# A change to a kernel

A Trainium2 kernel in Tile for eight cores. Each change is traced through the code before it is run; then its result is given, and at the end why.

## The inputs

From the reference program:

~~~python
D_MODEL = 1024
BATCH = 1
SEQ = 1024
DEPTH = 1
N_HEADS = 8
HEAD_DIM = 64
ATTN_WIDTH = N_HEADS * HEAD_DIM
IDX_HEADS = 8
IDX_DIM = 64
INDEX_TOPK_MAX = 256
CONV_WIDTH = 512
CONV_GROUPS = 8
CONV_K = 3
N_BRANCHES = 2
D_FF = 2816
FFN_CONV_K = 3
Q_BLOCK = 64
EPS = 1e-6
kernel_name = "hybrid_gated_dsa_shortconv_convffn"
SPLIT_SIZES = (
    ATTN_WIDTH,
    ATTN_WIDTH,
    ATTN_WIDTH,
    IDX_HEADS * IDX_DIM,
    IDX_DIM,
    IDX_HEADS,
    CONV_WIDTH,
    CONV_WIDTH,
    CONV_WIDTH,
    N_BRANCHES * D_MODEL,
)
IN_COLS = sum(SPLIT_SIZES)
_drawn_inputs = setup_float32
def setup_float32(seed: int = 0) -> dict:
    key = jax.random.key(0)
    ks = jax.random.split(key, 16)
    f32 = jnp.float32
    def nrm(k, shape, scale):
        return jax.random.normal(k, shape, f32) * scale
    return {
        "x": jax.random.normal(ks[0], (BATCH, SEQ, D_MODEL), f32),
        "norm_mix_g": 1.0 + nrm(ks[1], (DEPTH, D_MODEL), 0.02),
        "w_in": nrm(ks[2], (DEPTH, D_MODEL, IN_COLS), D_MODEL ** -0.5),
        "b_gate": nrm(ks[3], (DEPTH, N_BRANCHES * D_MODEL), 0.02),
        "w_attn_out": nrm(ks[4], (DEPTH, ATTN_WIDTH, D_MODEL), ATTN_WIDTH ** -0.5),
        "conv_w": nrm(ks[5], (DEPTH, CONV_K, CONV_WIDTH), CONV_K ** -0.5),
        "w_conv_out": nrm(ks[6], (DEPTH, CONV_WIDTH, D_MODEL), CONV_WIDTH ** -0.5),
        "w_o": nrm(ks[7], (DEPTH, D_MODEL, D_MODEL), D_MODEL ** -0.5),
        "norm_ffn_g": 1.0 + nrm(ks[8], (DEPTH, D_MODEL), 0.02),
        "w_up": nrm(ks[9], (DEPTH, D_MODEL, 2 * D_FF), D_MODEL ** -0.5),
        "ffn_conv_w": nrm(ks[10], (DEPTH, FFN_CONV_K, 2 * D_FF), FFN_CONV_K ** -0.5),
        "w_down": nrm(ks[11], (DEPTH, D_FF, D_MODEL), D_FF ** -0.5),
        "norm_final_g": 1.0 + nrm(ks[12], (D_MODEL,), 0.02),
    }
def setup_float32(seed=0):
    import zlib
    import numpy as np
    out = dict(_drawn_inputs(seed))
    spreads = {}
    factors = {'b_gate': 8.0, 'norm_ffn_g': 4.434, 'norm_final_g': 2.894}
    for name, (base, spread) in spreads.items():
        noise = np.random.default_rng([zlib.crc32(name.encode()), seed]).standard_normal(out[name].shape)
        drawn = base * np.exp(spread * noise) if base else spread * noise
        out[name] = __import__('jax').numpy.asarray(drawn.astype(out[name].dtype))
    for name, factor in factors.items():
        out[name] = (out[name] * factor).astype(out[name].dtype)
    return out
def setup_inputs():
    return {k: jnp.asarray(v).astype(jnp.bfloat16) for k, v in setup_float32(0).items()}
~~~

## The kernel

This version passes the check below. Parts that the changes do not touch are left out, as marked.

~~~python
import numpy as np
import ml_dtypes
import concourse.bass as bass
from concourse import mybir
from concourse.libnrt import PhysicalAddress
from concourse.kernels.custom_comms.operand import get_peer_info
BF = mybir.dt.bfloat16
F32 = mybir.dt.float32
ACTF = mybir.ActivationFunctionType
ALU = mybir.AluOpType
AX = mybir.AxisListType
P = 128
NC = 8
D = 1024
KT = 8
FL = 352
FD = [(0, 128), (128, 128), (256, 96)]
FT = [(0, 128, 128), (128, 128, 128), (256, 64, 128)]
EPS = 1e-6
NEG = -1e30
NI = 6
GROUPS = [list(range(8))]
def input_shard_spec():
    eight = ("core_a", "core_b", "hbm")
    return {
        "x": (None, eight, None),
        "w_down": (None, eight, None),
    }
def kernel(tc, ins, outs):
    nc = tc.nc
    bf16 = ml_dtypes.bfloat16
    pid = nc.partition_id()
    dep = mybir.DependencyInfo(mybir.DependencyClass.NoSync, mybir.DependencyReason.SCHED_ONLY)
    sdep = mybir.DependencyInfo(mybir.DependencyClass.Sync, mybir.DependencyReason.DATA)
    ident_d = nc.inline_tensor(np.eye(P, dtype=np.float32).astype(bf16), name="c_ident")
    cst = np.zeros((NC, P, 48), dtype=np.float32)
    pos = np.arange(P)[None, :] + P * np.arange(NC)[:, None]
    cst[:, :, 0] = pos
    cst[:, :, 1] = pos >= 256
    cst[:, :, 2] = np.where(pos >= 256, 0.0, -1e29)
    cst[:, :, 5] = (np.arange(P)[None, :] // 64) == (np.arange(NC)[:, None] % 2)
    cst[:, :, 8:16] = 2.0 * np.arange(1, 9) + 512.0
    cst[:, :, 15] = 1e9
# ... lines 44 to 49 left out
    cst_d = nc.inline_tensor(cst, name="c_tab")
    dmn = np.zeros((NC, P, 2, 64), dtype=np.float32)
    for c_ in range(NC):
        dmn[c_, np.arange(P), c_ % 2, np.arange(P) % 64] = 1.0
    dm_d = nc.inline_tensor(dmn.reshape(NC, P, P).astype(bf16), name="c_dup")
    w_in3 = ins["w_in"][0].rearrange("(k p) c -> p k c", p=P)
    wup3 = ins["w_up"][0].rearrange("(k p) c -> p k c", p=P)
    wo3 = ins["w_o"][0].rearrange("(k p) c -> p k c", p=P)
    x_d = ins["x"][0]
    with tc.sbuf_pool(name="sb", bufs=1) as sb:
        ikx = sb.tile([P, NC, P], BF, name="ikx")
        kv = sb.tile([P, NC, 1024], BF, name="kv")
        xg = sb.tile([P, NC, KT, P], BF, name="xg")
        rs0 = sb.tile([P, NC, 512], BF, name="rs0")
        rs1 = sb.tile([P, NC, 512], BF, name="rs1")
        og = kv[:]
        with tc.collective(replica_groups=GROUPS, shared_outs=[ikx[:], kv[:], xg[:], rs0[:], rs1[:]], sems=21) as cc:
            s_ik, s_xn, s_kv, s_gt, s_ga, s_r0, s_r1, s_r2, s_r3, *s_x = cc.sems
            s_xg, s_out = s_x[0:4], s_x[4:12]
            early_cm = tc.sbuf_pool(name="early", bufs=1)
# ... lines 70 to 72 left out
            def big(name):
                return ps.tile([P, 1024], F32, tag="m2", bufs=3, name=name)
            def one(shape, name, tag="f", dt=F32):
                return ps.tile(shape, dt, tag=tag, bufs=1, name=name)
            x_sb = sb.tile([P, D], BF, name="x_sb")
            nc.sync.dma_start(out=x_sb[:], in_=x_d[:, :])
            junk = sb.tile([P, D], BF, name="junk")
            zz = early.tile([P, 512], BF, name="zz", tag="g1")
            nc.vector.memset(zz[:], 0.0)
            warm = early.tile([P, 1], F32, name="warm")
            nc.vector.memset(warm[:], 1.0)
            nc.scalar.activation(warm[:], warm[:], ACTF.Sqrt)
            p_w = ps.tile([P, 512], F32, tag="m2", bufs=3, name="p_w")
            for i in range(5):
                nc.tensor.matmul(p_w[:], lhsT=zz[:, 0:128], rhs=zz[:], start=True, stop=True)
            gmix = early.tile([1, D], BF, name="gmix", tag="t2d")
            nc.sync.dma_start(out=gmix[:], in_=ins["norm_mix_g"][0:1, :])
            orow = early.tile([1, P], BF, name="orow")
            nc.vector.memset(orow[:], 1.0)
            p_gm = [ps.tile([P, 512], F32, tag="m2", bufs=3, name="p_gm") for c in range(2)]
            for c in range(2):
                mgm = nc.tensor.matmul(p_gm[c][:], lhsT=orow[:], rhs=gmix[:, c * 512:(c + 1) * 512], start=True, stop=True)
            wq = {}
            wki = early.tile([P, KT, 72], BF, name="wki")
            nc.sync.dma_start(out=wki[:], in_=w_in3[:, :, 2048:2120])
            ident = sb.tile([P, P], BF, name="ident")
            nc.sync.dma_start(out=ident[:], in_=ident_d[:, :])
            wA = early.tile([P, KT, 512], BF, name="wA", tag="wA")
            nc.sync.dma_start(out=wA[:, 0:4, :], in_=w_in3[:, 0:4, 1536:2048])
            nc.sync.dma_start(out=wA[:, 4:8, :], in_=w_in3[:, 4:8, 1536:2048])
            tab = sb.tile([P, 48], F32, name="tab")
            nc.sync.dma_start(out=tab[:], in_=cst_d[bass.ds(pid, 1), :, :].rearrange("o p f -> (o p) f"))
            wk = sb.tile([P, KT, 512], BF, name="w_k", tag="w", bufs=7)
            wq["k"] = wk
            nc.sync.dma_start(out=wk[:, 0:5, :], in_=w_in3[:, 0:5, 512:1024])
            vec = early.tile([P, P], BF, name="vec")
            nc.gpsimd.memset(vec[:], 0.0)
            nc.sync.dma_start(out=vec[0:2, :], in_=ins["b_gate"][0].rearrange("(h c) -> h c", h=2)[:, bass.ds(pid * P, P)])
            for half in range(2):
                nc.sync.dma_start(out=vec[2:5, 64 * half:64 * half + 64], in_=ins["conv_w"][0][:, bass.ds(pid * 64, 64)])
            dm = early.tile([P, P], BF, name="dm")
            nc.sync.dma_start(out=dm[:], in_=dm_d[bass.ds(pid, 1), :, :].rearrange("o p f -> (o p) f"))
            vec2 = early.tile([P, P], BF, name="vec2")
            nc.gpsimd.memset(vec2[:], 0.0)
            def wload(nm, src, shape=(P, KT, 512)):
                t = sb.tile(list(shape), BF, name="w_" + nm, tag="w", bufs=7)
                wq[nm] = t
                return nc.sync.dma_start(out=t[:], in_=src)
            kvm = early.tile([P, 1024], BF, name="kvm")
            gsend = early.tile([P, NC, 256], BF, name="gsend")
            gsend2 = early.tile([P, NC, 128], BF, name="gsend2")
            u = early.tile([P, 514], BF, name="u")
            nc.gpsimd.memset(u[0:64, 0:2], 0.0)
            keyrow = early.tile([P, 1024], F32, name="keyrow", tag="t4")
            nc.gpsimd.iota(keyrow[:], pattern=[[1, 1024]], base=0, channel_multiplier=0, allow_small_or_imprecise_dtypes=True)
            n1_add = []
            def rstd_of(src, nm, scale):
                ss = sb.tile([P, 2], F32, name=nm + "_ss")
                nc.scalar.activation(junk[:, 0:512], src[:, 0:512], ACTF.Square, scale=D ** -0.5, accum_out=ss[:, 0:1])
                nc.vector.tensor_tensor_reduce(junk[:, 512:1024], src[:, 512:1024], src[:, 512:1024], 1.0 / D, EPS, ALU.mult, ALU.add, ss[:, 1:2])
                m2 = sb.tile([P, 1], F32, name=nm + "_m2")
                n1_add.append(nc.vector.tensor_tensor(m2[:], ss[:, 0:1], ss[:, 1:2], op=ALU.add))
                rs = sb.tile([P, 1], F32, name=nm + "_rs")
                nc.scalar.activation(rs[:], m2[:], ACTF.Sqrt)
                return rs
            rs = rstd_of(x_sb, "n1", 1.0)
            for i in range(3):
                mm = nc.tensor.matmul(p_w[:], lhsT=zz[:, 0:128], rhs=zz[:], start=True, stop=True)
                tc.add_manual_dep(mm.ins, mgm.ins.name, dep, reason="after gain row")
            xg1 = early.tile([P, D], BF, name="xg1", tag="t2a")
            xn = early.tile([P, D], BF, name="xn", tag="t2b")
            for c in range(2):
                sl = slice(c * 512, (c + 1) * 512)
                mx = nc.vector.tensor_tensor(xg1[:, sl], x_sb[:, sl], p_gm[c][:], op=ALU.mult)
                if c == 0:
                    tc.add_manual_dep(mx.ins, n1_add[0].ins.name, dep, reason="after sum")
                    n1_rec = nc.vector.reciprocal(rs[:], rs[:])
                    tc.add_manual_dep(n1_rec.ins, mx.ins.name, dep, reason="after gain")
                else:
                    tc.add_manual_dep(mx.ins, n1_rec.ins.name, dep, reason="after reciprocal")
# ... lines 153 to 156 left out
            xT = early.tile([P, KT, P], BF, name="xT")
# ... lines 158 to 161 left out
            for i in range(2):
                mw = nc.tensor.matmul(p_w[:], lhsT=zz[:, 0:128], rhs=zz[:], start=True, stop=True)
                tc.add_manual_dep(mw.ins, mm.ins.name, dep, reason="after transposes")
            mxc = nc.scalar.copy(xT[:, 0:4, :], pt0[:])
            wex = early.tile([P, 1], F32, name="wex")
            nc.vector.memset(wex[:], 0.0)
            mwe = nc.scalar.activation(wex[:], wex[:], ACTF.Exp)
            tc.add_manual_dep(mwe.ins, mxc.ins.name, dep, reason="after transposes")
            nc.vector.tensor_copy(xT[:, 4:8, :], pt1[:])
            wik2 = early.tile([P, KT, P], BF, name="wik2", tag="t2c")
            nc.gpsimd.tensor_copy(wik2[:, :, 0:64], wki[:, :, 0:64])
            nc.gpsimd.tensor_copy(wik2[:, :, 64:128], wki[:, :, 0:64])
            ikm = early.tile([P, P], BF, name="ikm")
# ... lines 175 to 181 left out
            gate = early.tile([P, 1], F32, name="gate")
            gm = nc.gpsimd.memset(gate[:], 0.0)
            tc.add_manual_dep(gm.ins, trig.ins.name, dep, reason="after ik send")
            cc.wait_inc(s_ik, 16, acquire=[ikx[:]])
            cc.wait_inc(s_xn, 16, acquire=[xg[:]])
            def gated(d, g, why):
                tc.add_manual_dep(d.ins, g.ins.name, sdep, reason=why)
            gated(nc.sync.dma_start(out=wk[:, 5:8, :], in_=w_in3[:, 5:8, 512:1024]), gm, "behind ik send")
            wc = sb.tile([P, KT, 512], BF, name="w_c", tag="w", bufs=7)
# ... lines 191 to 207 left out
            iqT = early.tile([P, 4, P], BF, name="iqT")
            p_iq = ps.tile([P, 2, 4, P], F32, tag="m2", bufs=3, name="p_iq")
            for b in range(4):
                for k in range(KT):
                    mm = nc.tensor.matmul(p_iq[:, b // 2, b % 2, :], lhsT=wA[:, k, b * P:(b + 1) * P], rhs=xT[:, k, :], start=(k == 0), stop=(k == KT - 1))
                    if b == 0 and k == 0:
                        tc.add_manual_dep(mm.ins, mik.ins.name, dep, reason="after ik")
# ... lines 215 to 219 left out
            iw = early.tile([P, 8], BF, name="iw")
            nc.vector.tensor_scalar(iw[:], p_iw[:], (8 ** -0.5) * (64 ** -0.5), None, op0=ALU.mult)
            dg = early.tile([P, 8, P], BF, name="dg")
            for h0, n in ((0, 2), (2, 3), (5, 3)):
                dgi = nc.gpsimd.tensor_tensor(dg[:, h0:h0 + n, :], ident[:].rearrange("p (o f) -> p o f", o=1).broadcast_to([P, n, P]), iw[:, h0:h0 + n].rearrange("p (h o) -> p h o", o=1).broadcast_to([P, n, P]), op=ALU.mult)
            cbias = early.tile([P, 1024], BF, name="cbias")
            cbi = nc.gpsimd.tensor_scalar(cbias[:], keyrow[:], tab[:, 0:1], NEG, op0=ALU.is_gt, op1=ALU.mult)
            tc.add_manual_dep(cbi.ins, dgi.ins.name, dep, reason="after diag")
# ... lines 228 to 230 left out
            def inorder(mm):
                if prev:
                    tc.add_manual_dep(mm.ins, prev[-1].ins.name, dep, reason="in order")
                prev.append(mm)
                return mm
            def dots(j, cs):
                for h in (2 * j, 2 * j + 1):
                    if h not in rls:
                        rls[h] = early.tile([P, 1024], BF, name="rl", bufs=6)
# ... lines 240 to 248 left out
                for c in cs:
                    nc.scalar.activation(rls[2 * j][:, c * 512:(c + 1) * 512], p_ds[c][0], ACTF.Relu)
                    nc.vector.tensor_scalar(rls[2 * j + 1][:, c * 512:(c + 1) * 512], p_ds[c][1], 0.0, None, op0=ALU.max)
            def accum(j, cs=(0, 1)):
                for c in cs:
                    for h in (2 * j, 2 * j + 1):
                        mm = inorder(nc.tensor.matmul(p_sc[:, c * 512:(c + 1) * 512], lhsT=dg[:, h, :], rhs=rls[h][:, c * 512:(c + 1) * 512],
                                                      start=(h == 0), stop=(h == 7)))
                return mm
            with tc.high_priority():
# ... lines 259 to 269 left out
                S = early.tile([P, 1024], F32, name="S")
                Sp = early.tile([P, 1024], F32, name="Sp")
                jD = early.tile([P, 1024], BF, name="jD", tag="t2d")
                jA = early.tile([P, 1024], BF, name="jA")
                sm = early.tile([P, 64], F32, name="sm")
# ... lines 275 to 278 left out
                wt = early.tile([P, 32], F32, name="wt")
                wti = nc.gpsimd.tensor_scalar(wt[:], tab[:, 16:48], rng, 0.0, op0=ALU.mult, op1=ALU.add)
                T = early.tile([P, 2], F32, name="T", bufs=2)
                nc.vector.tensor_scalar(T[:], tab[:, 3:5], rng, mn, op0=ALU.mult, op1=ALU.add)
                spi = nc.gpsimd.tensor_tensor(Sp[:], S[:], mn.broadcast_to([P, 1024]), op=ALU.subtract)
                tc.add_manual_dep(spi.ins, wti.ins.name, dep, reason="after steps")
                hi = sm[:, 3:4]
                signs = []
                for i in range(NI):
                    cnt = early.tile([P, 4], F32, name="cnt", bufs=2)
# ... lines 289 to 291 left out
                    if i < NI - 1:
                        base = early.tile([P, 2], F32, name="base", bufs=2)
# ... lines 294 to 296 left out
                    if i < NI - 1:
                        T = early.tile([P, 2], F32, name="T", bufs=2)
# ... lines 299 to 302 left out
                M = early.tile([P, 1024], F32, name="M", tag="t4")
# ... lines 304 to 312 left out
                mb = early.tile([P, 1024], BF, name="mb", tag="t2a")
                nc.vector.tensor_scalar(mb[:], Sp[:], thr2, -NEG, op0=ALU.is_lt, op1=ALU.mult)
            p_k = one([P, 4, P], "p_k", "f")
            for b in range(4):
                for k in range(KT):
                    mm = nc.tensor.matmul(p_k[:, b, :], lhsT=wq["k"][:, k, b * P:(b + 1) * P], rhs=xT[:, k, :], start=(k == 0), stop=(k == KT - 1))
                    if b == 0 and k == 0:
                        tc.add_manual_dep(mm.ins, last_acc.ins.name, dep, reason="after scores")
            def behind(ins_, i):
                tc.add_manual_dep(ins_.ins, signs[i].ins.name, dep, reason="between searches")
            behind(nc.scalar.copy(kvm[:, 0:512].rearrange("p (b t) -> p b t", t=P), p_k[:]), 0)
            vecT = sb.tile([P, 64], F32, name="vecT")
# ... lines 325 to 327 left out
            vb = sb.tile([P, 2], F32, name="vb")
            nc.gpsimd.tensor_scalar(vb[:], vecT[:, 0:2], 0.5, 0.0, op0=ALU.mult, op1=ALU.add)
            cch = early.tile([P, 512], BF, name="cch", tag="t2c")
            ccc = early.tile([P, 512], BF, name="ccc")
            ccb = early.tile([P, 512], BF, name="ccb")
            cv = early.tile([P, 512], BF, name="cv", tag="wA")
            gs = early.tile([P, 512], BF, name="gs")
            def packed(nm, off, dst, i):
                t = ps.tile([P, 512], F32, tag="m2", bufs=3, name=nm)
                for k in range(KT):
                    for c in range(2):
                        mm = nc.tensor.matmul(t[64 * c:64 * c + 64, :], lhsT=wc[:, k, off:off + 64], rhs=xg[:, 4 * c:4 * c + 4, k, :], start=(k == 0), stop=(k == KT - 1))
                        if off == 0 and c == 0 and k == 0:
                            tc.add_manual_dep(mm.ins, last_acc.ins.name, dep, reason="after scores")
                behind(nc.scalar.copy(dst[:], t[:]), i)
                return mm
            dw = early.tile([P, 3, P], BF, name="dw")
# ... lines 345 to 348 left out
            for k in range(KT):
                mm = nc.tensor.matmul(p_v[:], lhsT=xT[:, k, :], rhs=wq["v"][:, k, :], start=(k == 0), stop=(k == KT - 1))
                if k == 0:
                    tc.add_manual_dep(mm.ins, last_acc.ins.name, dep, reason="after scores")
            behind(nc.scalar.copy(kvm[:, 512:1024], p_v[:]), 2)
            cc.remote_dma_broadcast_einops(kv[:], kvm[:], remote_sem=s_kv, repeat="R p f -> S p R f")
            gate2 = early.tile([P, 1], F32, name="gate2")
            gm2 = nc.gpsimd.memset(gate2[:], 0.0)
            tc.add_manual_dep(gm2.ins, cc.last_trigger.ins.name, dep, reason="after kv send")
            cc.wait_inc(s_kv, 16, acquire=[kv[:]])
            gated(wload("co", ins["w_conv_out"][0].rearrange("(k p) c -> p k c", p=P), (P, 4, D)), gm2, "behind kv send")
            wload("ao", ins["w_attn_out"][0].rearrange("(k p) c -> p k c", p=P), (P, 4, D))
# ... lines 361 to 364 left out
            qT = early.tile([P, 4, P], BF, name="qT")
            p_q = one([P, 4, P], "p_q", "f")
            for b in range(4):
                for k in range(KT):
                    mm = nc.tensor.matmul(p_q[:, b, :], lhsT=wq["q"][:, k, b * P:(b + 1) * P], rhs=xT[:, k, :], start=(k == 0), stop=(k == KT - 1))
                    if b == 0 and k == 0:
                        tc.add_manual_dep(mm.ins, last_cb.ins.name, dep, reason="after conv")
# ... lines 372 to 378 left out
            def seq(e, ins_):
                if e in last:
                    tc.add_manual_dep(ins_.ins, last[e].ins.name, dep, reason="in order")
                last[e] = ins_
                return ins_
            p_gs = {}
            def gate(i, c, ks, tag="m2"):
                if (i, c) not in p_gs:
                    p_gs[i, c] = ps.tile([P, 512], F32, tag=tag, bufs=3 if tag == "m2" else 1, name="p_g")
                for k in ks:
                    seq("pe", nc.tensor.matmul(p_gs[i, c][:], lhsT=wc[:, k, 256 + 128 * i:384 + 128 * i], rhs=xg[:, 4 * c:4 * c + 4, k, :], start=(k == 0), stop=(k == KT - 1)))
            def gate_out(i, c):
                gdst = gsend[:, 4 * c:4 * c + 4, 0:128] if i else gsend2[:, 4 * c:4 * c + 4, :]
                seq("act", nc.scalar.activation(gdst, p_gs[i, c][:].rearrange("p (r t) -> p r t", t=P), ACTF.Tanh, bias=vb[:, i:i + 1], scale=0.5))
# ... lines 393 to 401 left out
            with tc.high_priority(offset=600):
                aT = early.tile([P, 4, P], BF, name="aT")
                at = early.tile([P, 8, 64], BF, name="at")
                nm = early.tile([P, 8], F32, name="nm")
                sums = early.tile([P, 8], F32, name="sums")
                rec = early.tile([P, 8], F32, name="rec")
                pls, pes, pbs_, pTs, pos = {}, {}, {}, {}, []
                def logits(*hs):
                    for h in hs:
                        pls[h] = big("p_l")
                    for c in range(2):
                        for h in hs:
                            lo_ = 64 * (h % 2)
                            seq("pe", nc.tensor.matmul(pls[h][:, c * 512:(c + 1) * 512], lhsT=qT[lo_:lo_ + 64, h // 2, :],
                                                       rhs=kv[lo_:lo_ + 64, 4 * c:4 * c + 4, (h // 2) * P:(h // 2 + 1) * P], start=True, stop=True))
                def top(h):
                    seq("dve", nc.vector.tensor_tensor_reduce(pls[h][:], mb[:], pls[h][:], 1.0, 3e38, ALU.add, ALU.min, nm[:, h:h + 1]))
                def soft(h):
                    pes[h] = early.tile([P, 1024], BF, name="pe", tag="rl", bufs=6)
                    seq("act", nc.scalar.activation(pes[h][:], pls[h][:], ACTF.Exp, bias=nm[:, h:h + 1], scale=-1.0, accum_out=sums[:, h:h + 1]))
                def flip(h):
                    pbs_[h] = ps.tile([P, KT, P], BF, tag="m2", bufs=3, name="p_bm") if h == 6 else one([P, KT, P], "p_b", "f", BF)
                    for k in range(KT):
                        seq("pe", nc.tensor.transpose(pbs_[h][:, k, :], pes[h][:, k * P:(k + 1) * P], ident[:]))
                def flop(h):
                    pTs[h] = early.tile([P, KT, P], BF, name="pT", bufs=5)
                    seq("dve", nc.vector.tensor_copy(pTs[h][:], pbs_[h][:]))
                def value(h):
                    if not pos:
                        pos.append(one([P, 8, 64], "p_o", "po"))
                    for k in range(KT):
                        seq("pe", nc.tensor.matmul(pos[0][:, h, :], lhsT=pTs[h][:, k, :], rhs=kv[:, k, 512 + 64 * h:576 + 64 * h], start=(k == 0), stop=(k == KT - 1)))
                def norm(hf_):
                    hs = slice(4 * hf_, 4 * hf_ + 4)
                    seq("dve", nc.vector.reciprocal(rec[:, hs], sums[:, hs]))
                    seq("dve", nc.vector.tensor_tensor(at[:, hs, :], pos[0][:, hs, :], rec[:, hs].rearrange("p (h o) -> p h o", o=1).broadcast_to([P, 4, 64]), op=ALU.mult))
                def turn(hf_):
                    p_a = one([P, 2, P], "p_a", "f", BF)
                    for b in range(2):
                        seq("pe", nc.tensor.transpose(p_a[:, b, :], at[:, 4 * hf_ + 2 * b:4 * hf_ + 2 * b + 2, :].rearrange("p a b -> p (a b)"), ident[:]))
                    seq("act", nc.scalar.copy(aT[:, 2 * hf_:2 * hf_ + 2, :], p_a[:]))
                gc = early.tile([P, 8, P], BF, name="gc")
                pco = []
                def convout(b0, b1):
                    if not pco:
                        pco.append(ps.tile([P, 8, P], F32, tag="m2", bufs=3, name="p_co"))
                    for b in range(b0, b1):
                        for k in range(4):
                            seq("pe", nc.tensor.matmul(pco[0][:, b, :], lhsT=wq["co"][:, k, b * P:(b + 1) * P], rhs=cT[:, k, :], start=(k == 0), stop=(k == 3)))
# ... lines 451 to 454 left out
                gate4 = early.tile([P, 1], F32, name="gate4")
                gm4 = nc.gpsimd.memset(gate4[:], 0.0)
                tc.add_manual_dep(gm4.ins, cc.last_trigger.ins.name, dep, reason="after gate send")
                cc.wait_inc(s_gt, 16, acquire=[rs0[:, :, 0:256]])
                for c in range(2):
                    d = wload("o%d" % c, wo3[:, :, c * 512:(c + 1) * 512])
                    if c == 0:
                        gated(d, gm4, "behind gate send")
                cT = early.tile([P, 4, P], BF, name="cT")
# ... lines 464 to 498 left out
                tc.add_manual_dep(cc.last_trigger.ins, cti.ins.name, dep, reason="after conv sum")
                gate3 = early.tile([P, 1], F32, name="gate3")
                gm3 = nc.gpsimd.memset(gate3[:], 0.0)
                tc.add_manual_dep(gm3.ins, cc.last_trigger.ins.name, dep, reason="after gate send")
                cc.wait_inc(s_ga, 16, acquire=[rs1[:, :, 0:128]])
                soft(6)
                flip(4)
# ... lines 506 to 527 left out
                turn(1)
                seq("dve", nc.vector.scalar_tensor_tensor(gc[:], rs0[:, :, 0:128], 1.0, pco[0][:], op0=ALU.add, op1=ALU.mult))
            vecT2 = sb.tile([P, 32], F32, name="vecT2")
            pv2 = one([P, 32], "pv2", "f", BF)
            nc.tensor.transpose(pv2[:], vec2[0:32, :], ident[0:32, 0:32])
            nc.scalar.copy(vecT2[:], pv2[:])
            mg = early.tile([P, 8, P], BF, name="mg")
            pbs = [ps.tile([P, 4, P], F32, tag="m2", bufs=3, name="p_ba") for hh in range(2)]
# ... lines 536 to 540 left out
            for hh in range(2):
                pb = pbs[hh]
                for q in range(2 * hh, 2 * hh + 2):
                    t1 = early.tile([P, 2, P], BF, name="t1", bufs=2)
                    ti = nc.vector.scalar_tensor_tensor(t1[:], rs1[:, 2 * q:2 * q + 2, 0:128], 1.0, pb[:, 2 * (q % 2):2 * (q % 2) + 2, :], op0=ALU.add, op1=ALU.mult)
                    if q:
                        tc.add_manual_dep(ti.ins, mi.ins.name, dep, reason="in order")
                    mi = nc.vector.tensor_tensor(mg[:, 2 * q:2 * q + 2, :], t1[:], gc[:, 2 * q:2 * q + 2, :], op=ALU.add)
            wrs = early.tile([P, 1], F32, name="wrs")
            nc.vector.memset(wrs[:], 1.0)
            seq("act", nc.scalar.activation(wrs[:], wrs[:], ACTF.Sqrt))
            hres = sb.tile([P, D], F32, name="hres")
            chunks = [(0, 512), (512, 256), (768, 128), (896, 128)]
            ss2 = sb.tile([P, 5], F32, name="ss2")
            p_hs = [ps.tile([P, 512], F32, tag="m2", bufs=3, name="p_hh") for c in range(2)]
            last.pop("pe")
            def oproj(c, ks):
                w = (512, 256)[c]
                for k in ks:
                    seq("pe", nc.tensor.matmul(p_hs[c][:, 0:w], lhsT=mg[:, k, :], rhs=wq["o%d" % c][:, k, 0:w], start=(k == 0), stop=(k == KT - 1)))
            oproj(0, (0, 1))
            oproj(1, (0, 1))
# ... lines 563 to 566 left out
            p_h3s = [ps.tile([P, 128], F32, tag="m2", bufs=3, name="p_h3") for c in range(2)]
            for c in range(2):
                for k in range(KT):
                    mlast = seq("pe", nc.tensor.matmul(p_h3s[c][:], lhsT=mg[:, k, :], rhs=wq["o1"][:, k, 256 + 128 * c:384 + 128 * c], start=(k == 0), stop=(k == KT - 1)))
            xn2 = early.tile([P, D], BF, name="xn2", tag="t2b")
            for q, src in enumerate((p_hs[0][:], p_hs[1][:, 0:256], p_h3s[0][:], p_h3s[1][:])):
                c0, w = chunks[q]
                sl = slice(c0, c0 + w)
                nc.vector.scalar_tensor_tensor(hres[:, sl], src, 0.5, x_sb[:, sl], op0=ALU.mult, op1=ALU.add)
                if q == 0:
                    nc.scalar.activation(junk[:, sl], hres[:, sl], ACTF.Square, scale=D ** -0.5, accum_out=ss2[:, 0:1])
                    (nc.gpsimd.tensor_copy if q == 1 else nc.scalar.copy)(xn2[:, sl], hres[:, sl])
                else:
                    (nc.gpsimd.tensor_copy if q == 1 else nc.scalar.copy)(xn2[:, sl], hres[:, sl])
                    if q == 1:
                        nc.vector.tensor_tensor_reduce(junk[:, sl], hres[:, sl], hres[:, sl], 1.0 / D, EPS, ALU.mult, ALU.add, ss2[:, 1:2])
                    if q == 2:
                        nc.vector.tensor_tensor(ss2[:, 3:4], ss2[:, 0:1], ss2[:, 1:2], op=ALU.add)
                    if q == 3:
                        nc.vector.tensor_tensor_reduce(junk[:, 768:1024], hres[:, 768:1024], hres[:, 768:1024], 1.0 / D, ss2[:, 3:4], ALU.mult, ALU.add, ss2[:, 4:5])
            rs2 = sb.tile([P, 1], F32, name="rs2")
            nc.scalar.activation(rs2[:], ss2[:, 4:5], ACTF.Sqrt)
            nc.vector.reciprocal(rs2[:], rs2[:])
            p_w2 = one([P, 512], "p_w2", "po")
            for i in range(6):
                mm = nc.tensor.matmul(p_w2[:], lhsT=ident[:], rhs=cT[:], start=True, stop=True)
                if i == 0:
                    tc.add_manual_dep(mm.ins, mlast.ins.name, dep, reason="after out projection")
            rd = early.tile([P, P], BF, name="rd")
            nc.vector.tensor_scalar(rd[:], ident[:], rs2[:], None, op0=ALU.mult)
            xT2 = early.tile([P, KT, P], BF, name="xT2")
            gv = vecT2[:, 18:26].rearrange("p (k o) -> p k o", o=1)
            pt2s = [one([P, 4, P], "pt2", "po" if kh else "f") for kh in range(2)]
            for k in range(KT):
                mtr = nc.tensor.matmul(pt2s[k // 4][:, k % 4, :], lhsT=xn2[:, k * P:(k + 1) * P], rhs=rd[:], start=True, stop=True)
            qs = [(0, 1), (1, 2), (2, 4), (4, 8)]
            for q, (ka, kb) in enumerate(qs):
                n = kb - ka
                if ka < 4:
                    nc.vector.tensor_tensor(xT2[:, ka:kb, :], pt2s[0][:, ka:kb, :], gv[:, ka:kb, :].broadcast_to([P, n, P]), op=ALU.mult)
                else:
                    for k in range(ka, kb):
                        mxt = nc.scalar.activation(xT2[:, k, :], pt2s[1][:, k - 4, :], ACTF.Copy, scale=vecT2[:, 18 + k:19 + k])
                cc.remote_dma_broadcast_einops(xg[:, :, ka:kb, :].rearrange("p r k t -> p r (k t)"), xT2[:, ka:kb, :].rearrange("p k t -> p (k t)"),
                                               remote_sem=s_xg[q], repeat="R p f -> S p R f")
            for q, (ka, kb) in enumerate(qs):
                cc.wait_inc(s_xg[q], 16, acquire=[xg[:, :, ka:kb, :]])
            wu = []
            for i in range(2):
# ... lines 616 to 619 left out
            wd = sb.tile([P, 3, D], BF, name="wd", tag="w", bufs=7)
            for i, (o, n) in enumerate(FD):
                nc.sync.dma_start(out=wd[0:n, i, :], in_=ins["w_down"][0][o:o + n, :])
            gfin = sb.tile([P, D], BF, name="gfin")
            dgf = nc.sync.dma_start(out=gfin[:], in_=ins["norm_final_g"].rearrange("(o c) -> o c", o=1).broadcast_to([P, D]))
            gated(dgf, gm3, "behind gate send")
            ps_cm.__exit__(None, None, None)
            early_cm.__exit__(None, None, None)
            late_cm = tc.sbuf_pool(name="late", bufs=1, reuse_waits="tile")
            late = late_cm.__enter__()
            ps2_cm = tc.psum_pool(name="ps2", bufs=1, reuse_waits="tile")
            ps2 = ps2_cm.__enter__()
            upb = {(h, i): late.tile([P, 1026], BF, name="upb%d%d" % (h, i)) for h in range(2) for i in range(2)}
            for h in range(2):
                upb[h, 2] = late.tile([P, 514], BF, name="upb%d2" % h)
            upb[0, 3] = late.tile([P, 514], BF, name="upb3")
            for (h, i), t in upb.items():
                nc.gpsimd.memset(t[:, 0:2], 0.0)
            act = [late.tile([P, 1024], BF, name="act%d" % i) for i in range(3)]
            wsil = late.tile([P, 1], F32, name="wsil")
            mws = nc.scalar.activation(wsil[:], rs2[:], ACTF.Silu)
            tc.add_manual_dep(mws.ins, mxt.ins.name, dep, reason="after last transpose")
            p_wm = ps2.tile([P, 512], F32, name="p_wm", tag="dn", bufs=2)
            for i in range(8):
                mm = nc.tensor.matmul(p_wm[:], lhsT=ident[:], rhs=junk[:, 0:512], start=True, stop=True)
                if i == 0:
                    tc.add_manual_dep(mm.ins, mtr.ins.name, dep, reason="after transposes")
            groups = [(c, i, half) for c in range(2) for i in range(2) for half in range(2)]
            groups[4:4] = [(0, 2, 0), (0, 2, 1), (0, 3, 0)]
            pus = {}
            def up(g, ks):
                c, i, half = groups[g]
                if g not in pus:
                    pus[g] = ps2.tile([P, 512], F32, name="p_u", tag="dn" if g in (4, 5) else "u", bufs=2 if g in (4, 5) else 4)
                if i < 2:
                    parts = [(0, P, half, c)]
                elif i == 2:
                    parts = [(64 * cc_, 64, half, cc_) for cc_ in range(2)]
                else:
                    parts = [(64 * h + 32 * cc_, 32, h, cc_) for h in range(2) for cc_ in range(2)]
                o = (0, 128, 256, 320)[i]
                for k in ks:
                    for (p0, n, h, c_) in parts:
                        nc.tensor.matmul(pus[g][p0:p0 + n, :], lhsT=wu[h][:, k, o:o + n], rhs=xg[:, 4 * c_:4 * c_ + 4, k, :], start=(k == 0), stop=(k == KT - 1))
            for ks in [range(*q) for q in qs]:
                for g in range(6):
                    up(g, ks)
            sils = {}
            for g, (c, i, half) in enumerate(groups):
                if g >= 6:
                    up(g, range(8))
                pu = pus[g]
                ub = upb[half, i]
                nc.scalar.copy(ub[:, 2 + 512 * c:514 + 512 * c], pu[:])
                if i == 2:
                    nc.scalar.copy(ub[64:128, 0:2], pu[0:64, 510:512])
                elif i == 3:
                    for p0 in (0, 64):
                        nc.scalar.copy(ub[p0 + 32:p0 + 64, 0:2], pu[p0:p0 + 32, 510:512])
                v0 = 26 if i == 3 else (half * 3 + i) * 3
                cvt = late.tile([P, 512], BF, name="cvt", bufs=4)
                if half == 0:
                    nc.scalar.activation(cvt[:], pu[:], ACTF.Copy, scale=vecT2[:, v0 + 2:v0 + 3])
                    taps = (0, 1)
                else:
                    nc.vector.tensor_scalar(cvt[:], ub[:, 512 * c:512 * c + 512], vecT2[:, v0:v0 + 1], None, op0=ALU.mult)
                    taps = (1, 2)
                for j in taps:
                    nc.vector.scalar_tensor_tensor(cvt[:], ub[:, 512 * c + j:512 * c + j + 512], vecT2[:, v0 + j:v0 + j + 1], cvt[:], op0=ALU.mult, op1=ALU.add)
                if half == 0:
                    sil = late.tile([P, 512], BF, name="sil", bufs=3)
                    if i == 3:
                        nc.scalar.activation(sil[64:128, :], cvt[0:64, :], ACTF.Silu)
                        for q in range(2):
                            b = 64 + 32 * q
                            nc.gpsimd.tensor_tensor(act[2][64:96, 512 * q:512 * q + 512], cvt[b:b + 32, :], sil[b:b + 32, :], op=ALU.mult)
                    else:
                        msl = nc.scalar.activation(sil[:], cvt[:], ACTF.Silu)
                    sils[(c, i)] = sil
                else:
                    sil = sils[(c, i)]
                    if i == 2:
                        for q in range(2):
                            nc.gpsimd.tensor_tensor(act[2][0:64, 512 * q:512 * q + 512], cvt[64 * q:64 * q + 64, :], sil[64 * q:64 * q + 64, :], op=ALU.mult)
                        continue
                    e = nc.vector if g == len(groups) - 1 else nc.gpsimd
                    e.tensor_tensor(act[i][:, 512 * c:512 * c + 512], cvt[:], sils[(c, i)][:], op=ALU.mult)
            hhi = late.tile([P, 128], BF, name="hhi")
            nc.gpsimd.tensor_copy(hhi[:], hres[:, 896:1024])
            hlo = late.tile([P, 128], BF, name="hlo")
            nc.gpsimd.tensor_tensor(hlo[:], hres[:, 896:1024], hhi[:], op=ALU.subtract)
            pieces = [(0, 384, rs0[:, :, 0:384], s_r0), (384, 256, rs1[:, :, 0:256], s_r1), (640, 256, rs1[:, :, 256:512], s_r2), (896, 128, rs0[:, :, 384:512], s_r3)]
            nt = 0
            for pi, (c0, w, rsb, sem) in enumerate(pieces):
                part = late.tile([P, NC, w], BF, name="part%d" % pi)
                for r in range(8):
                    tg, nb = (("dn", 2), ("u", 4), ("u", 4))[nt % 3]
                    nt += 1
                    pd = ps2.tile([P, 512], F32, name="p_dn", tag=tg, bufs=nb)
                    for i, (o, n) in enumerate(FD):
                        nc.tensor.matmul(pd[:, 0:w], lhsT=act[i][0:n, r * P:(r + 1) * P], rhs=wd[0:n, i, c0:c0 + w], start=(i == 0), stop=(i == 2))
                    if r % 2 == 0 or (pi == 0 and r < 4):
                        lastdr = nc.scalar.copy(part[:, r, :], pd[:, 0:w])
                    else:
                        nc.vector.tensor_copy(part[:, r, :], pd[:, 0:w])
                cc.remote_dma_broadcast_einops(rsb, part[:], remote_sem=sem, rearrange="R p S f -> S p R f")
                cc.wait_inc(sem, 16, acquire=[rsb])
            hf = late.tile([P, D], F32, name="hf")
            hg = late.tile([P, D], F32, name="hg")
            ss = late.tile([P, 6], F32, name="ss3")
            wrs3 = late.tile([P, 1], F32, name="wrs3")
            nc.vector.memset(wrs3[:], 1.0)
            mwr = nc.scalar.activation(wrs3[:], wrs3[:], ACTF.Sqrt)
            tc.add_manual_dep(mwr.ins, lastdr.ins.name, dep, reason="after last drain")
            for r in range(3):
                nc.vector.tensor_tensor(hres[:, 0:384], hres[:, 0:384], rs0[:, r, 0:384], op=ALU.add)
            for pi in (1, 2):
                c0, w, rsb, sem = pieces[pi]
                pa_ = nc.gpsimd.tensor_tensor(hres[:, c0:c0 + w], hres[:, c0:c0 + w], rsb[:, 0, :], op=ALU.add)
                tc.add_manual_dep(pa_.ins, cc.last_trigger.ins.name, dep, reason="after last send")
            for pi, (c0, w, rsb, sem) in enumerate(pieces):
                p_f = ps2.tile([P, 512], F32, name="p_ff", tag=("ff", "ff", "dn", "dn")[pi], bufs=2)
# ... lines 742 to 755 left out
                tc.add_manual_dep(hgi.ins, cc.last_trigger.ins.name, dep, reason="after last send")
                if pi < 2:
                    nc.scalar.activation(junk[:, sl], hf[:, sl], ACTF.Square, scale=D ** -0.5, accum_out=ss[:, pi:pi + 1])
                else:
                    jq = nc.vector.tensor_tensor_reduce(junk[:, sl], hf[:, sl], hf[:, sl], 1.0 / D, EPS, ALU.mult, ALU.add, ss[:, 2:3])
                    tq = nc.vector.tensor_tensor(ss[:, 5:6], ss[:, 0:1], ss[:, 1:2], op=ALU.add)
                    tc.add_manual_dep(tq.ins, jq.ins.name, dep, reason="after squares")
            rs3 = late.tile([P, 1], F32, name="rs3")
# ... lines 764 to 773 left out
            for arm in tc.SwitchCoreId([mybir.EngineType.Pool], n=128):
# ... lines 775 to 780 left out
                else:
                    inc = sum(get_peer_info(place[arm.logical + q], root).peer_dma_mask.bit_count() for q in range(1, 8))
                    for sem, sl in zip(s_out, cuts):
                        cc.wait_inc(sem, inc, acquire=[og[sl, 1:8, :]])
            ps2_cm.__exit__(None, None, None)
            late_cm.__exit__(None, None, None)
# ... lines 787 to 792 left out
~~~

## The check

Each version is built for the chip and then run in the instruction-level simulator with its race detector on. The run must end, and the outputs must be finite and agree with the reference within bounds. A version can fail by a data race, a semaphore race, a deadlock, NaN or inf, wrong values, a read of memory that it has not written, or a refusal by the build. The simulator fills memory that was never written with NaN and refuses most reads of bytes that still belong to an earlier tile. Tile gives a tile its slot at its first write; tiles of one tag take their slots in the order in which the code first writes them, while other ready work may be reordered; a deadlock over slots is found when the kernel is built. The race detector takes semaphore waits and drains, with what follows from them, as order. Queue order serves between TensorE's matmuls and transposes, except in the row-tile case below; on another engine it does not order a compute instruction's write after an earlier compute instruction's read, whatever the distance. It also counts as data races, when nothing orders them, two engines on one PSUM bank and 32-partition quadrant, reads included; two matmuls from different row tiles of one tiling mode into one bank and quadrant; and two Pool instructions in which different Q7 cores both read or both write the same 16 partitions, the cores being counted from each operand's start partition. A wait on an engine's compute instruction covers its earlier compute instructions. Most reads of SBUF or PSUM bytes last written under another tensor's name are refused, padding included.

## Change 1, to the kernel above

~~~diff
--- before.py
+++ after.py
@@ -62,10 +62,11 @@
         xg = sb.tile([P, NC, KT, P], BF, name="xg")
         rs0 = sb.tile([P, NC, 512], BF, name="rs0")
         rs1 = sb.tile([P, NC, 512], BF, name="rs1")
+        rrow = sb.tile([P, NC, P], F32, name="rrow")
         og = kv[:]
-        with tc.collective(replica_groups=GROUPS, shared_outs=[ikx[:], kv[:], xg[:], rs0[:], rs1[:]], sems=21) as cc:
+        with tc.collective(replica_groups=GROUPS, shared_outs=[ikx[:], kv[:], xg[:], rs0[:], rs1[:], rrow[:]], sems=22) as cc:
             s_ik, s_xn, s_kv, s_gt, s_ga, s_r0, s_r1, s_r2, s_r3, *s_x = cc.sems
-            s_xg, s_out = s_x[0:4], s_x[4:12]
+            s_xg, s_out, s_rr = s_x[0:4], s_x[4:12], s_x[12]
             early_cm = tc.sbuf_pool(name="early", bufs=1)
             early = early_cm.__enter__()
             ps_cm = tc.psum_pool(name="ps", bufs=1)
@@ -550,7 +551,7 @@
             nc.vector.memset(wrs[:], 1.0)
             seq("act", nc.scalar.activation(wrs[:], wrs[:], ACTF.Sqrt))
             hres = sb.tile([P, D], F32, name="hres")
-            chunks = [(0, 512), (512, 256), (768, 128), (896, 128)]
+            chunks = [(0, 256), (256, 256), (512, 256), (768, 128), (896, 128)]
             ss2 = sb.tile([P, 5], F32, name="ss2")
             p_hs = [ps.tile([P, 512], F32, tag="m2", bufs=3, name="p_hh") for c in range(2)]
             last.pop("pe")
@@ -569,46 +570,57 @@
                 for k in range(KT):
                     mlast = seq("pe", nc.tensor.matmul(p_h3s[c][:], lhsT=mg[:, k, :], rhs=wq["o1"][:, k, 256 + 128 * c:384 + 128 * c], start=(k == 0), stop=(k == KT - 1)))
             xn2 = early.tile([P, D], BF, name="xn2", tag="t2b")
-            for q, src in enumerate((p_hs[0][:], p_hs[1][:, 0:256], p_h3s[0][:], p_h3s[1][:])):
+            xT2 = early.tile([P, KT, P], BF, name="xT2")
+            gv = vecT2[:, 18:26].rearrange("p (k o) -> p k o", o=1)
+            pt2s = [one([P, 4, P], "pt2", "po" if kh else "f", BF) for kh in range(2)]
+            qs = [(0, 2), (2, 4), (4, 6), (6, 8)]
+            srcs = (p_hs[0][:, 0:256], p_hs[0][:, 256:512], p_hs[1][:, 0:256], p_h3s[0][:], p_h3s[1][:])
+            def spread(q):
+                ka, kb = qs[q]
+                for k in range(ka, kb):
+                    mtr_ = nc.tensor.transpose(pt2s[k // 4][:, k % 4, :], xn2[:, k * P:(k + 1) * P], ident[:])
+                if q < 2:
+                    nc.vector.tensor_tensor(xT2[:, ka:kb, :], pt2s[0][:, ka:kb, :], gv[:, ka:kb, :].broadcast_to([P, kb - ka, P]), op=ALU.mult)
+                else:
+                    for k in range(ka, kb):
+                        spread.mxt = nc.scalar.activation(xT2[:, k, :], pt2s[1][:, k - 4, :], ACTF.Copy, scale=vecT2[:, 18 + k:19 + k])
+                return mtr_
+            def share(q):
+                ka, kb = qs[q]
+                cc.remote_dma_broadcast_einops(xg[:, :, ka:kb, :].rearrange("p r k t -> p r (k t)"), xT2[:, ka:kb, :].rearrange("p k t -> p (k t)"),
+                                               remote_sem=s_xg[q], repeat="R p f -> S p R f")
+            for q, src in enumerate(srcs):
                 c0, w = chunks[q]
                 sl = slice(c0, c0 + w)
                 nc.vector.scalar_tensor_tensor(hres[:, sl], src, 0.5, x_sb[:, sl], op0=ALU.mult, op1=ALU.add)
-                if q == 0:
-                    nc.scalar.activation(junk[:, sl], hres[:, sl], ACTF.Square, scale=D ** -0.5, accum_out=ss2[:, 0:1])
-                    (nc.gpsimd.tensor_copy if q == 1 else nc.scalar.copy)(xn2[:, sl], hres[:, sl])
-                else:
-                    (nc.gpsimd.tensor_copy if q == 1 else nc.scalar.copy)(xn2[:, sl], hres[:, sl])
-                    if q == 1:
-                        nc.vector.tensor_tensor_reduce(junk[:, sl], hres[:, sl], hres[:, sl], 1.0 / D, EPS, ALU.mult, ALU.add, ss2[:, 1:2])
-                    if q == 2:
-                        nc.vector.tensor_tensor(ss2[:, 3:4], ss2[:, 0:1], ss2[:, 1:2], op=ALU.add)
-                    if q == 3:
-                        nc.vector.tensor_tensor_reduce(junk[:, 768:1024], hres[:, 768:1024], hres[:, 768:1024], 1.0 / D, ss2[:, 3:4], ALU.mult, ALU.add, ss2[:, 4:5])
+                nc.scalar.copy(xn2[:, sl], hres[:, sl])
+                if q < 3:
+                    spread(q)
+                    share(q)
+                if q == 1:
+                    nc.scalar.activation(junk[:, 0:512], hres[:, 0:512], ACTF.Square, scale=D ** -0.5, accum_out=ss2[:, 0:1])
+                elif q == 2:
+                    nc.vector.tensor_tensor_reduce(junk[:, sl], hres[:, sl], hres[:, sl], 1.0 / D, EPS, ALU.mult, ALU.add, ss2[:, 1:2])
+                elif q == 4:
+                    mtr = spread(3)
+                    share(3)
+                    nc.vector.tensor_tensor(ss2[:, 3:4], ss2[:, 0:1], ss2[:, 1:2], op=ALU.add)
+                    nc.vector.tensor_tensor_reduce(junk[:, 768:1024], hres[:, 768:1024], hres[:, 768:1024], 1.0 / D, ss2[:, 3:4], ALU.mult, ALU.add, ss2[:, 4:5])
             rs2 = sb.tile([P, 1], F32, name="rs2")
-            nc.scalar.activation(rs2[:], ss2[:, 4:5], ACTF.Sqrt)
+            mxt = nc.scalar.activation(rs2[:], ss2[:, 4:5], ACTF.Sqrt)
             nc.vector.reciprocal(rs2[:], rs2[:])
-            p_w2 = one([P, 512], "p_w2", "po")
-            for i in range(6):
-                mm = nc.tensor.matmul(p_w2[:], lhsT=ident[:], rhs=cT[:], start=True, stop=True)
-                if i == 0:
-                    tc.add_manual_dep(mm.ins, mlast.ins.name, dep, reason="after out projection")
-            rd = early.tile([P, P], BF, name="rd")
-            nc.vector.tensor_scalar(rd[:], ident[:], rs2[:], None, op0=ALU.mult)
-            xT2 = early.tile([P, KT, P], BF, name="xT2")
-            gv = vecT2[:, 18:26].rearrange("p (k o) -> p k o", o=1)
-            pt2s = [one([P, 4, P], "pt2", "po" if kh else "f") for kh in range(2)]
-            for k in range(KT):
-                mtr = nc.tensor.matmul(pt2s[k // 4][:, k % 4, :], lhsT=xn2[:, k * P:(k + 1) * P], rhs=rd[:], start=True, stop=True)
-            qs = [(0, 1), (1, 2), (2, 4), (4, 8)]
-            for q, (ka, kb) in enumerate(qs):
-                n = kb - ka
-                if ka < 4:
-                    nc.vector.tensor_tensor(xT2[:, ka:kb, :], pt2s[0][:, ka:kb, :], gv[:, ka:kb, :].broadcast_to([P, n, P]), op=ALU.mult)
-                else:
-                    for k in range(ka, kb):
-                        mxt = nc.scalar.activation(xT2[:, k, :], pt2s[1][:, k - 4, :], ACTF.Copy, scale=vecT2[:, 18 + k:19 + k])
-                cc.remote_dma_broadcast_einops(xg[:, :, ka:kb, :].rearrange("p r k t -> p r (k t)"), xT2[:, ka:kb, :].rearrange("p k t -> p (k t)"),
-                                               remote_sem=s_xg[q], repeat="R p f -> S p R f")
+            rd = early.tile([P, 2, P], BF, name="rd")
+            nc.vector.tensor_scalar(rd[:, 0, :], ident[:], rs2[:], None, op0=ALU.mult)
+            nc.vector.scalar_tensor_tensor(rd[:, 1, :], ident[:], rs2[:], rd[:, 0, :], op0=ALU.mult, op1=ALU.subtract)
+            ones = early.tile([P, P], BF, name="ones")
+            nc.gpsimd.memset(ones[:], 1.0)
+            p_r = one([P, P], "p_r", "f")
+            for e in range(2):
+                nc.tensor.matmul(p_r[:], lhsT=ones[:], rhs=rd[:, e, :], start=(e == 0), stop=(e == 1))
+            rme = early.tile([P, P], F32, name="rme")
+            nc.vector.tensor_copy(rme[:], p_r[:])
+            cc.remote_dma_broadcast_einops(rrow[:], rme[:], remote_sem=s_rr, repeat="R p f -> S p R f")
+            cc.wait_inc(s_rr, 16, acquire=[rrow[:]])
             for q, (ka, kb) in enumerate(qs):
                 cc.wait_inc(s_xg[q], 16, acquire=[xg[:, :, ka:kb, :]])
             wu = []
@@ -640,10 +652,16 @@
             mws = nc.scalar.activation(wsil[:], rs2[:], ACTF.Silu)
             tc.add_manual_dep(mws.ins, mxt.ins.name, dep, reason="after last transpose")
             p_wm = ps2.tile([P, 512], F32, name="p_wm", tag="dn", bufs=2)
-            for i in range(8):
+            for i in range(2):
                 mm = nc.tensor.matmul(p_wm[:], lhsT=ident[:], rhs=junk[:, 0:512], start=True, stop=True)
                 if i == 0:
                     tc.add_manual_dep(mm.ins, mtr.ins.name, dep, reason="after transposes")
+            rp = [late.tile([P, 512], F32, name="rp%d" % i) for i in range(2)]
+            for q in range(2):
+                nc.gpsimd.tensor_copy(rp[0][64 * q:64 * q + 64, :], rrow[64 * q:64 * q + 64, 4 * q:4 * q + 4, :].rearrange("p r t -> p (r t)"))
+            for q in range(4):
+                e_ = q % 2
+                nc.gpsimd.tensor_copy(rp[1][32 * q:32 * q + 32, :], rrow[32 * q:32 * q + 32, 4 * e_:4 * e_ + 4, :].rearrange("p r t -> p (r t)"))
             groups = [(c, i, half) for c in range(2) for i in range(2) for half in range(2)]
             groups[4:4] = [(0, 2, 0), (0, 2, 1), (0, 3, 0)]
             pus = {}
@@ -670,20 +688,17 @@
                     up(g, range(8))
                 pu = pus[g]
                 ub = upb[half, i]
-                nc.scalar.copy(ub[:, 2 + 512 * c:514 + 512 * c], pu[:])
+                rw = rrow[:, 4 * c:4 * c + 4, :].rearrange("p r t -> p (r t)") if i < 2 else rp[i - 2][:]
+                nc.vector.tensor_tensor(ub[:, 2 + 512 * c:514 + 512 * c], pu[:], rw, op=ALU.mult)
                 if i == 2:
-                    nc.scalar.copy(ub[64:128, 0:2], pu[0:64, 510:512])
+                    nc.scalar.copy(ub[64:128, 0:2], ub[0:64, 512:514])
                 elif i == 3:
                     for p0 in (0, 64):
-                        nc.scalar.copy(ub[p0 + 32:p0 + 64, 0:2], pu[p0:p0 + 32, 510:512])
+                        nc.scalar.copy(ub[p0 + 32:p0 + 64, 0:2], ub[p0:p0 + 32, 512:514])
                 v0 = 26 if i == 3 else (half * 3 + i) * 3
                 cvt = late.tile([P, 512], BF, name="cvt", bufs=4)
-                if half == 0:
-                    nc.scalar.activation(cvt[:], pu[:], ACTF.Copy, scale=vecT2[:, v0 + 2:v0 + 3])
-                    taps = (0, 1)
-                else:
-                    nc.vector.tensor_scalar(cvt[:], ub[:, 512 * c:512 * c + 512], vecT2[:, v0:v0 + 1], None, op0=ALU.mult)
-                    taps = (1, 2)
+                nc.scalar.activation(cvt[:], ub[:, 512 * c + 2:512 * c + 514], ACTF.Copy, scale=vecT2[:, v0 + 2:v0 + 3])
+                taps = (0, 1)
                 for j in taps:
                     nc.vector.scalar_tensor_tensor(cvt[:], ub[:, 512 * c + j:512 * c + j + 512], vecT2[:, v0 + j:v0 + j + 1], cvt[:], op0=ALU.mult, op1=ALU.add)
                 if half == 0:
~~~

### Trace

1. The hunks in order.
 - Setup: new `rrow` in `sb` ([P, 8, 128] F32), `sems=21` becomes 22, and `s_rr = s_x[12]` is added.
 - `chunks` becomes five entries.
 - The second-norm block: `xT2` and `pt2s` (now BF, tags "f" and "po") move up. `spread` and `share` transpose and send data without the rstd per chunk pair. `p_w2` and its six matmuls go. `rd` doubles to [P, 2, P]. `ones`, `p_r` (tag "f") and `rme` are new, with a broadcast into `rrow` and a wait on `s_rr`.
 - `late`: the warm-up matmuls fall from 8 to 2, and `rp0` and `rp1` are filled on Pool.
 - Group loop: `ub` becomes `pu * rw`, halo copies read `ub`, and `cvt` starts from tap 2 for both halves.

2. Semaphores. The unpack names 9, so `s_x` holds 22 - 9 = 13. `s_x[0:4]`, `s_x[4:12]` and `s_x[12]` are disjoint and cover all 13. `s_rr` gets one broadcast per core and one `wait_inc(s_rr, 16, ...)`, the form that `s_kv` uses for the same eight-core broadcast. No count is left over.

3. Are the chunk indices consistent? q=0 writes `hres[0:256]` and `xn2[0:256]`; `spread(0)` transposes k=0,1, which are columns 0..255. q=1 covers 256..511 and k=2,3; q=2 covers 512..767 and k=4,5, into `pt2s[1][:, 0:2]`. q=3 only fills 768..895; q=4 fills 896..1023 and then `spread(3)` runs k=6,7. Each transpose reads columns already written under `xn2`. The square sums use 0..511, 512..767 and 768..1023, and `ss2[:, 3:4]` is formed before its use. All ranges are covered.

4. PSUM. "m2" takes 3 x 2 banks, "f" one and "po" one, 8 in all. `pt2s[0]` follows `pv2` on "f", and `p_r` follows `pt2s[0]`; `pt2s[1]` follows `p_o` on "po". Each predecessor's last reader is earlier in the code. `p_h3s[1]` needs the slot of `p_hs[0]`, freed by the q=0 and q=1 VectorE reads, which need neither `p_h3s`, so no cycle arises. Transposes into one bank while VectorE reads its earlier half are two accesses to one tensor's bank, which Tile orders. BF input into a BF output is the transpose form that the PSUM page of the Trainium skill allows; each output run is 128 elements, even and aligned.

5. Are the values right? `p_r` sums `ones` against `rd[:, 0]` and then against the residue `rd[:, 1]`, so every partition holds the rstd of token t to nearly fp32. `rrow[p, R, t]` then matches the token order of `xg[:, 4c:4c+4, k, :]`. Scaling after the projection is linear per token, so it equals scaling before. For i=2, partitions 64q hold ranks 4q..4q+3, as `rp[0]` does; for i=3, partition block q of 32 holds half q//2 and token half q%2, as `e_ = q % 2` does. The halo: token 511 of `ub[0:64]` sits at 2 + 511 = 513, so `512:514` is the old `510:512` of `pu`. Taps 2, 0, 1 cover all three for both halves. Values agree.

6. Operands in the group loop. `nc.vector.tensor_tensor(ub, pu, rw)` has one PSUM input and one SBUF input, and `pu` is written on all 128 partitions for i=2 (64 + 64) and for i=3 (4 x 32). That is legal. The Pool copies use SBUF only. `rp[0]` q=1 starts at 64, so core 2 reads partitions 96..111, while `rp[1]` q=3 starts at 96 and its core 0 reads the same bytes. Does anything order them? No printed wait does; whether Tile adds one is not shown, so this stays a possible race, met only at run time.

7. Space. `rrow` stays for the whole kernel at 8 x 128 x 4 = 4096 bytes per partition, and `sb` is open together with `early`. Is there room? Printed `sb` tiles, in bytes: `ikx` 2048, `kv` 16384, `xg` 16384, `rs0` and `rs1` 16384, giving 51200; tag "w" 7 x 8192 = 57344, giving 108544; `x_sb` and `junk` 4096; `ident` 256; `tab` 192; `hres` 4096; `gfin` 2048; `vecT`, `vecT2`, `vb` and the [P, 1]-like tiles about 576 with 32-byte padding. That is 119808 before and 123904 after.

8. Printed `early` tiles: "g1" 1024, "t2d" 2048, `orow` 256, `wki` 1152, "wA" 8192, `vec`, `dm` and `vec2` 768, `kvm` 2048, `gsend` 4096, `gsend2` 2048, `u` 1056, "t4" 4096, "t2a", "t2b", "t2c" and `xT` 8192, `ikm` 256, `iqT` 1024, `dg` 2048, `cbias` 2048, "rl" 12288, `S` and `Sp` 8192, `jA` 2048, `sm` and `wt` 384. Then `ccc`, `ccb` and `gs` 3072, `dw` 768, `qT`, `aT` and `at` 3072, `pT` 10240, `gc` 2048, `cT` 1024, `mg` 2048, `t1` 1024, `xT2` 2048, and about 544 for small tiles including `T`, `cnt` and `base`. This comes to 89152 without `rd`. Before, `rd` adds 256: 89408. After, `rd` 512, `ones` 256 and `rme` 512 make it 90432.

9. Totals: before 119808 + 89408 = 209216; after 123904 + 90432 = 214336. The SBUF page of the Trainium skill gives 224 KiB active less 16 KiB of DMA scratch, about 208 KiB or 212992 bytes. The former version fits with 3776 to spare on the printed tiles; the new one exceeds it by 1344, and tiles in unseen lines can only add. The tag sharing ("t2a", `cv` on "wA") keeps the same footprint, as no new tile joins an existing SBUF tag. `late` does not relieve this, since `early` closes before it opens.

10. Weighing: arithmetic, semaphores and PSUM order close. The Pool read overlap of step 6 is possible but would come only in the run. The space excess comes at allocation, on every schedule, before any instruction runs, if the limit is the 208 KiB stated. The forecast is a refusal by the build for lack of SBUF, with some doubt because the margin is small and the limit is given as approximate.

Verdict before the run: the build refuses it (chance of passing: 30 in 100).

### Result

The version was refused by the build.

~~~text
ValueError: Not enough space for pool "early" with 88.3125 kb per partition, max_allocated=0 in MemoryType.SB. There was 86.84375 kb per partition left
Pool allocated at kernel.py:81
~~~

## Trying a fix

Steps 7 to 9 found it: step 8's 90432 bytes for "early" are the message's 88.3125 kb, against 86.84375 left, 1504 bytes short. A repair must free that; `xT2` can take the slot of `mb`, dead by then. Step 6's Pool overlap on `rrow` needs ScalarE.

~~~diff
--- before.py
+++ after.py
@@ -571,5 +571,5 @@
                     mlast = seq("pe", nc.tensor.matmul(p_h3s[c][:], lhsT=mg[:, k, :], rhs=wq["o1"][:, k, 256 + 128 * c:384 + 128 * c], start=(k == 0), stop=(k == KT - 1)))
             xn2 = early.tile([P, D], BF, name="xn2", tag="t2b")
-            xT2 = early.tile([P, KT, P], BF, name="xT2")
+            xT2 = early.tile([P, KT, P], BF, name="xT2", tag="t2a")
             gv = vecT2[:, 18:26].rearrange("p (k o) -> p k o", o=1)
             pt2s = [one([P, 4, P], "pt2", "po" if kh else "f", BF) for kh in range(2)]
@@ -659,8 +659,8 @@
             rp = [late.tile([P, 512], F32, name="rp%d" % i) for i in range(2)]
             for q in range(2):
-                nc.gpsimd.tensor_copy(rp[0][64 * q:64 * q + 64, :], rrow[64 * q:64 * q + 64, 4 * q:4 * q + 4, :].rearrange("p r t -> p (r t)"))
+                nc.scalar.copy(rp[0][64 * q:64 * q + 64, :], rrow[64 * q:64 * q + 64, 4 * q:4 * q + 4, :].rearrange("p r t -> p (r t)"))
             for q in range(4):
                 e_ = q % 2
-                nc.gpsimd.tensor_copy(rp[1][32 * q:32 * q + 32, :], rrow[32 * q:32 * q + 32, 4 * e_:4 * e_ + 4, :].rearrange("p r t -> p (r t)"))
+                nc.scalar.copy(rp[1][32 * q:32 * q + 32, :], rrow[32 * q:32 * q + 32, 4 * e_:4 * e_ + 4, :].rearrange("p r t -> p (r t)"))
             groups = [(c, i, half) for c in range(2) for i in range(2) for half in range(2)]
             groups[4:4] = [(0, 2, 0), (0, 2, 1), (0, 3, 0)]
~~~

Sharing the 2048-byte slot of "t2a" brings "early" to 88384 bytes against 88928 left. Every printed read of `mb` feeds the softmax, `mg`, `hres` and then `xT2`, so the slot wait cannot close a cycle. With no Pool read of `rrow` left, two Q7 cores cannot meet on it. The remaining risk is a later fault that the refusal hid, in the new broadcast, in PSUM slot order or in values; a pass is likelier than not. Chance of passing: 76 in 100.

The patched version passed the check.

The run confirms that sharing the "t2a" slot makes "early" fit; the patched version was not run on a chip. The patch cures the shortage and keeps the change. "`rrow` needs ScalarE" is not shown: no message reported that overlap. The patch's ScalarE lines give up Pool's share of the `rp` copies. The "t2c" slot, last printed for `cch`, is also 2048 bytes.

## Why change 1 failed

The rule comes from the message: a pool must fit in what the open pools leave. The SBUF page of the Trainium skill gives about 208 KiB per partition as the budget, and the code gives the sizes.

Before the change, 3616 bytes were free. The change adds 4096 to `sb`, which is open when "early" is placed, and 1024 to "early", 5120 in all.

On a chip. The build refuses this version, so no program exists and nothing reaches a chip.

The trace in hindsight. Steps 7 to 9 decided it, and step 8's total for "early" is exact. Step 9's shortfall of 1344 leaves out 160 bytes that lie outside the printed tiles; whether they are tiles in left-out lines or a limit slightly below 212992 is not shown. The spare 3776 is likewise 3616.

Step 5 is false in "nearly fp32": `rd` holds a BF16 value and a BF16 residue, so about 16 significant bits, enough for this check.

Step 6's doubt stays untested by the runs shown: the first stopped at the build, and the patched version makes the `rp` copies on ScalarE. The result settles step 10's doubt about space: "early" does not fit, although the exact limit is not printed.

To carry over. When a change adds a tile to a pool that stays open and new tiles to one nested inside it, add both growths in bytes against what is left per partition; here 4096 and 1024 bytes exceeded 3616 free.
